# A change to a kernel

A Trainium2 kernel in raw Bass. Each change is traced through the code before it is run; then its result is given, and at the end why.

## The inputs

From the reference program:

~~~python
D_MODEL = 1024
BATCH = 1
SEQ = 256
DEPTH = 2
ATTN_HEADS = 8
HEAD_DIM = 64
ATTN_WIDTH = ATTN_HEADS * HEAD_DIM
LRU_BLOCKS = 8
LRU_BLOCK_W = 64
LRU_WIDTH = LRU_BLOCKS * LRU_BLOCK_W
MIX_WIDTH = ATTN_WIDTH + LRU_WIDTH
IN_COLS = 3 * ATTN_WIDTH + 2 * LRU_WIDTH
DILATED_PAIRS = ((128, 1), (512, 4), (2048, 16))
Q_BLOCK = 128
ROT_DIM = HEAD_DIM // 4
ROPE_THETA = 500000.0
ATTN_SCALE = 1.0 / math.sqrt(HEAD_DIM)
NEG_INF = -1e30
CONV_W = 4
LRU_C = 8.0
D_FF = 3584
N_EXPERTS = 8
TOP_K = 2
N_DENSE = (DEPTH + 1) // 2
N_MOE = DEPTH // 2
RMS_EPS = 1e-6
kernel_name = "hymba_dilated_rglru_moe_trunk"
_drawn_inputs = setup_inputs
def setup_inputs(seed: int = 0) -> dict:
    key = jax.random.key(seed)
    ks = jax.random.split(key, 26)
    f32 = jnp.float32
    def nrm(k, shape, fan_in):
        return jax.random.normal(k, shape, f32) * (fan_in ** -0.5)
    def gain(k, shape):
        return 1.0 + 0.02 * jax.random.normal(k, shape, f32)
    x = jax.random.normal(ks[0], (BATCH, SEQ, D_MODEL), f32)
    offset = jax.random.randint(ks[1], (BATCH, 1), 0, 4096, dtype=jnp.int32)
    positions = (offset + jnp.arange(SEQ, dtype=jnp.int32)[None, :]).astype(jnp.int32)
    u = jax.random.uniform(ks[2], (DEPTH, LRU_WIDTH), f32, 0.9, 0.999)
    a0 = u ** (1.0 / LRU_C)
    lru_lambda = jnp.log(a0) - jnp.log1p(-a0)
    return {
        "x": x,
        "positions": positions,
        "pre_mix_g": gain(ks[3], (DEPTH, D_MODEL)),
        "w_in": nrm(ks[4], (DEPTH, D_MODEL, IN_COLS), D_MODEL),
        "conv_w": nrm(ks[5], (DEPTH, CONV_W, LRU_WIDTH), CONV_W),
        "conv_b": 0.02 * jax.random.normal(ks[6], (DEPTH, LRU_WIDTH), f32),
        "w_rgate": nrm(ks[7], (DEPTH, LRU_BLOCKS, LRU_BLOCK_W, LRU_BLOCK_W), LRU_BLOCK_W),
        "b_rgate": 0.02 * jax.random.normal(ks[8], (DEPTH, LRU_WIDTH), f32),
        "w_igate": nrm(ks[9], (DEPTH, LRU_BLOCKS, LRU_BLOCK_W, LRU_BLOCK_W), LRU_BLOCK_W),
        "b_igate": 0.02 * jax.random.normal(ks[10], (DEPTH, LRU_WIDTH), f32),
        "lru_lambda": lru_lambda,
        "attn_out_g": gain(ks[11], (DEPTH, ATTN_WIDTH)),
        "lru_out_g": gain(ks[12], (DEPTH, LRU_WIDTH)),
        "w_out": nrm(ks[13], (DEPTH, MIX_WIDTH, D_MODEL), MIX_WIDTH),
        "post_mix_g": gain(ks[14], (DEPTH, D_MODEL)),
        "pre_ffn_g": gain(ks[15], (DEPTH, D_MODEL)),
        "post_ffn_g": gain(ks[16], (DEPTH, D_MODEL)),
        "dense_w_gate": nrm(ks[17], (N_DENSE, D_MODEL, D_FF), D_MODEL),
        "dense_w_up": nrm(ks[18], (N_DENSE, D_MODEL, D_FF), D_MODEL),
        "dense_w_down": nrm(ks[19], (N_DENSE, D_FF, D_MODEL), D_FF),
        "router_w": nrm(ks[20], (N_MOE, D_MODEL, N_EXPERTS), D_MODEL),
        "moe_w_gate": nrm(ks[21], (N_MOE, N_EXPERTS, D_MODEL, D_FF), D_MODEL),
        "moe_w_up": nrm(ks[22], (N_MOE, N_EXPERTS, D_MODEL, D_FF), D_MODEL),
        "moe_w_down": nrm(ks[23], (N_MOE, N_EXPERTS, D_FF, D_MODEL), D_FF),
    }
def setup_inputs(seed=0):
    import zlib
    import numpy as np
    out = dict(_drawn_inputs(seed))
    spreads = {}
    factors = {'b_rgate': 8.0, 'b_igate': 8.0}
    for name, (base, spread) in spreads.items():
        noise = np.random.default_rng([zlib.crc32(name.encode()), seed]).standard_normal(out[name].shape)
        drawn = base * np.exp(spread * noise) if base else spread * noise
        out[name] = __import__('jax').numpy.asarray(drawn.astype(out[name].dtype))
    for name, factor in factors.items():
        out[name] = (out[name] * factor).astype(out[name].dtype)
    return out
~~~

## The kernel

This version passes the check below. Parts that the changes do not touch are left out, as marked.

~~~python
from contextlib import ExitStack
import math
import numpy as np
import concourse.bass as bass
from concourse import mybir
F32 = mybir.dt.float32
F32R = mybir.dt.float32r
I32 = mybir.dt.int32
ALU = mybir.AluOpType
ACT = mybir.ActivationFunctionType
AX_X = mybir.AxisListType.X
P = 128
T = 256
TT = T // P
D = 1024
DK = D // P
LAYERS = 2
HEADS, DH = 8, 64
AW = HEADS * DH
LW = 512
LJ = LW // P
ROT = DH // 4
HALF = ROT // 2
TAPS = 4
FF = 3584
EXPERTS = 8
EPS = 1e-6
NEG = -1e30
SCALE = 1.0 / math.sqrt(DH)
UCOLS = 2048
HCOLS = UCOLS // 2
RING = 7
AHEAD = 7
FC = UCOLS // DK
NCH = FF // FC
FPC = FC // P
EC = 512
ENC = FF // EC
ETC = EC // P
C = 128
NCHUNK = -(-T // C)
NCAND = (NCHUNK - 1) * EXPERTS
NEXTRA = (2 * T - 1) // C
NITEM = EXPERTS + NEXTRA
assert NCHUNK == 2
IN_ORDER = [6, 7, 8, 9, 0, 1, 2, 3, 4, 5]
OUT_ORDER = [2, 3, 0, 1]
def dense_units():
    order = [("gate", 0), ("up", 0)]
    for c in range(1, NCH):
        order += [("gate", c), ("up", c), ("down", c - 1)]
    return order + [("down", NCH - 1)]
def expert_units():
    def two(kind, c):
        return [(kind, c, 0), (kind, c, 1)]
    order = two("gate", 0) + two("up", 0)
    for c in range(1, ENC):
        order += two("gate", c) + two("up", c) + two("down", c - 1)
    return order + two("down", ENC - 1)
DENSE_UNITS = dense_units()
EXPERT_UNITS = expert_units()
NEU = len(EXPERT_UNITS)
PRE = []
# ... lines 64 to 68 left out
NPRE = len(PRE)
assert NEU % RING == 0 and (2 * NEU) % AHEAD == 0
PRE_AT = {u: n for n, u in enumerate(PRE)}
PARAM_COLS = [("conv_w", LAYERS * LJ * TAPS),
# ... lines 73 to 75 left out
CONST_COLS = [("ident", P), ("tri", P), ("iota", P), ("mask", T), ("inv_freq", HALF),
              ("first", EXPERTS), ("chunk0", NCAND), ("cand_e", NCAND), ("nth", NEXTRA),
              ("row0", EXPERTS), ("row_gap", EXPERTS), ("last", EXPERTS)]
def columns(table):
    at, out = 0, {}
    for name, n in table:
        out[name] = (at, at + n)
        at += n
    return out, at
PAR, NPAR = columns(PARAM_COLS)
CON, NCON = columns(CONST_COLS)
# ... lines 87 to 89 left out
    def put(name, v):
        a, b = CON[name]
        c[:, a:b] = v
# ... lines 93 to 108 left out
PRE_MIX, ATTN, POST_MIX, PRE_FFN, POST_FFN = range(5)
def stat(layer, which, tt):
    return (layer * 5 + which) * TT + tt
def build(nc, x, positions, consts, params, gains, gate_blocks, in_units, out_units,
          dense_gate, dense_up, dense_down, moe_gate, moe_up, moe_down, out):
    with ExitStack() as ctx:
        def sb(name, shape, dt=F32):
            return ctx.enter_context(nc.sbuf_tensor(name, shape, dt))
        def sem(name):
            return ctx.enter_context(nc.semaphore(name))
# ... lines 119 to 159 left out
        cand = sb("cand", [P, 3, NCAND])
        is_cand = sb("is_cand", [P, NEXTRA, NCAND])
        cand_work = sb("cand_work", [P, NEXTRA, NCAND])
        row_gap = sb("row_gap", [P, EXPERTS])
        last_off = sb("last_off", [P, EXPERTS])
        row_at = sb("row_at", [P, EXPERTS])
        last_gate = sb("last_gate", [P, 3, TT])
        row_f = sb("row_f", [P, TT, EXPERTS])
        dest_f = sb("dest_f", [P, 2, TT])
        dest_i = sb("dest_i", [P, 2, TT], I32)
        pair_gate = sb("pair_gate", [P, 2, TT])
        u_pad = sb("u_pad", [P, LJ, T + TAPS - 1])
        extra_f = sb("extra_f", [P, 1 + NEXTRA])
        extra_i = sb("extra_i", [P, 1 + NEXTRA], I32)
        def flat(t):
            return t[:, :, :].rearrange("p a b -> p (a b)")
        v_at = hn[:, :, 0:AW]
        o_at = hn[:, :, AW:2 * AW]
        rot = flat(lru_g)[:, 0:4 * 2 * HEADS * HALF].rearrange("p (a h d) -> p a h d", a=4, d=HALF)
        masked = flat(lru_d)[:, 0:6 * P].rearrange("p (a c) -> p a c", a=2)
        probs = flat(lru_g)[:, 0:6 * P].rearrange("p (a c) -> p a c", a=2)
        probsT = flat(lru_a)[:, 0:6 * P].rearrange("p (a c) -> p a c", a=2)
        junk = flat(lru_b)
        logitsT = flat(lru_g)[:, 0:T]
        silu = flat(lru_a).rearrange("p (a c) -> p a c", a=2)
        prod = flat(lru_b).rearrange("p (a c) -> p a c", a=2)
        ye = flat(lru_d)
        pick = flat(lru_g)[:, 0:TT * C].rearrange("p (t c) -> p t c", t=TT)
        pick_g = flat(lru_g)[:, TT * C:2 * TT * C].rearrange("p (t c) -> p t c", t=TT)
        pick_gT = flat(lru_g)[:, 2 * TT * C:2 * TT * C + T]
        rows_in = hn[:, 0, :]
        y_pair = [qk, hn]
        q_hi, k_hi = act_hi, act_lo
        q_lo, k_lo = hT_lo[:, 0:LJ, :], hT_hi[:, 0:LJ, :]
        psum = ctx.enter_context(nc.psum_tensor("psum", [P, 8, 512], F32))
        ps = [psum[:, i, :] for i in range(8)]
        NORM_BANKS = (0, 1, 6, 7)
        def cc(name, a=None, b=None):
            lo, hi = CON[name]
            return con[:, lo + (a or 0):(lo + b) if b is not None else hi]
        def pc(name, i):
            lo, _ = PAR[name]
            return par[:, lo + i:lo + i + 1]
        ident = cc("ident")
        x_loaded = [sem(f"x_loaded{i}") for i in range(TT)]
        consts_loaded = sem("consts_loaded")
        params_loaded = sem("params_loaded")
        pos_loaded = sem("pos_loaded")
        pre_gain_loaded = sem("pre_gain_loaded")
        gain_loaded = sem("gain_loaded")
        blocks_loaded = [sem(f"blocks_loaded{i}") for i in range(2)]
        unit_loaded = [sem(f"unit_loaded{i}") for i in range(RING)]
        hi_ready = sem("hi_ready")
        lo_ready = sem("lo_ready")
        half_done = sem("half_done")
        cleared = sem("cleared")
        sumsq_ready = sem("sumsq_ready")
        half_sq = sem("half_sq")
        pool_chain = sem("pool_chain")
        rstd_ready = sem("rstd_ready")
        hn_ready = sem("hn_ready")
        norm_tr = sem("norm_tr")
        hT_hi_ready = sem("hT_hi_ready")
        hT_ready = sem("hT_ready")
        angles_ready = sem("angles_ready")
        cs_ready = sem("cs_ready")
        explam_ready = sem("explam_ready")
        sp_ready = sem("sp_ready")
        rw_hi_ready = sem("rw_hi_ready")
        u_evac = sem("u_evac")
        conv_ready = sem("conv_ready")
        gelu_ready = sem("gelu_ready")
        gates_mm = sem("gates_mm")
# ... lines 233 to 296 left out
        x_rows = nc.dram_tensor("x_rows", ((NITEM + 1) * C, D), F32, kind="Internal").ap()
        y_rows = nc.dram_tensor("y_rows", (NITEM * C, D), F32, kind="Internal").ap()
# ... lines 299 to 302 left out
        def _(sync):
# ... lines 304 to 308 left out
            source = {"gate": dense_gate, "up": dense_up, "down": dense_down}
            for n, (kind, layer, i) in enumerate(PRE):
                if n >= RING:
                    sync.wait_ge(lo_ready, 2 * (n - RING + 1))
# ... lines 313 to 320 left out
            def item_loads(item, expert, final=False):
                for n, (kind, c, i) in enumerate(EXPERT_UNITS):
                    sync.wait_ge(lo_ready, item * (2 * NEU) + 2 * (NPRE + n - RING + 1))
                    sync.dma_start(ring[:, (NPRE + n) % RING, :],
                                   source_e[kind][expert, 2 * c + i]).then_inc(unit_loaded[(NPRE + n) % RING], 16)
                    if (kind, c, i) == ("gate", 4, 0) and not final:
                        sync.wait_ge(scattered, 16 * 2 * TT)
                        sync.wait_ge(gathered, item * 2 + 2)
                        sync.dma_start(rows_in, x_items[item + 1]).then_inc(rows_loaded, 16)
# ... lines 330 to 338 left out
            for tt in range(TT):
                for half, ready in enumerate((x_half, x_updated)):
                    d = slice(half * 512, (half + 1) * 512)
                    sync.wait_ge(ready, TT * (2 * LAYERS - 1) + tt + 1)
# ... lines 343 to 345 left out
        def _(pool):
            pool.memset(mhalf[:, :], -0.5).then_inc(pool_chain, 1)
            n = 1
            for layer in range(LAYERS):
                for which in (PRE_MIX, ATTN, POST_MIX, PRE_FFN, POST_FFN):
                    width = AW if which == ATTN else D
                    for tt in range(TT):
                        r = stat(layer, which, tt)
                        offset = EPS
                        if which == PRE_FFN or (layer, which) == (1, PRE_MIX):
                            pool.wait_ge(half_sq, TT * (2 * layer + (which == PRE_FFN) - 1) + tt + 1)
                            pool.tensor_scalar(ms_a[:, r:r + 1], ssq_a[:, r:r + 1], 1.0 / width, EPS,
                                               ALU.mult, ALU.add).then_inc(pool_chain, 1)
# ... lines 359 to 366 left out
                        pool.tensor_tensor(rstd[:, r:r + 1], ms[:, r:r + 1], mhalf[:, :],
                                           ALU.pow).then_inc(rstd_ready, 1)
                    if (layer, which) == (0, PRE_FFN):
                        pool.memset(flat(lru_g), 0.0).then_inc(rows_zero, 1)
                    if (layer, which) == (1, PRE_FFN):
                        pool.wait_ge(y_stored, 32)
                        pool.wait_ge(dest_ready, 1)
# ... lines 374 to 385 left out
        @block.tensor
        def _(pe):
            def product(dst, stationary, moving, start, stop):
                s_hi, s_lo = stationary
                m_hi, m_lo = moving
                pe.matmul(dst, s_hi, m_hi, start=start, stop=False)
                pe.matmul(dst, s_hi, m_lo, start=False, stop=False)
                return pe.matmul(dst, s_lo, m_hi, start=False, stop=stop)
            def warm(n, bank):
                for _ in range(n):
                    pe.matmul(ps[bank], ones[:, :], ones[:, :].unsqueeze(1).to_broadcast([P, 4, P]),
                              start=True, stop=True)
            def half_at(h):
                return w_hi[:, h % AHEAD, :], w_lo[:, h % AHEAD, :]
            def cols(w, lo, n, width):
                return lambda k: tuple(v[:, k * width + lo:k * width + lo + n] for v in w)
            def hT(k, a=0, b=T):
                return hT_hi[:, k, a:b], hT_lo[:, k, a:b]
            def norm_transposes(layer, which):
                n = 2 * layer + (which == PRE_FFN)
                if n == 0:
                    pe.wait_ge(cleared, 1)
                warm(5, 0)
                if n == 0:
                    pe.wait_ge(consts_loaded, 16)
                for tt in range(TT):
                    if n > 0 and tt == 1:
                        warm(1, 2)
                    for s in range(2):
                        pe.wait_ge(hn_ready, 2 * (TT * n + tt) + s + 1)
                        for k in range(4):
                            mm = pe.transpose(ps[NORM_BANKS[2 * tt + s]][:, k * P:(k + 1) * P],
                                              hn[:, tt, (4 * s + k) * P:(4 * s + k + 1) * P], ident)
                        mm.then_inc(norm_tr, 1)
                warm(1 + (n == 0), 2)
            def norm_wait(layer, which, s):
                pe.wait_ge(hT_ready, 4 * (2 * layer + (which == PRE_FFN)) + 3 + s)
            def channels(n, bank, layer=None):
                for s in range(2):
                    if layer is not None:
                        norm_wait(layer, PRE_MIX, s)
                    pe.wait_ge(lo_ready, 2 * n + s + 1)
                    for j in range(2):
                        w = cols(half_at(2 * n + s), j * P, P, FC)
                        for k in range(4):
                            mm = product(ps[bank + j][:, 0:T], w(k), hT(4 * s + k),
                                         start=(s == 0 and k == 0), stop=(s == 1 and k == 3))
                    mm.then_inc(half_done, 1)
            def tokens(n, bank, i, halves=(0, 1)):
                for s in halves:
                    pe.wait_ge(lo_ready, 2 * n + s + 1)
                    w = cols(half_at(2 * n + s), 0, EC, EC)
                    for tt in range(TT):
                        for k in range(2):
                            kk = 4 * i + 2 * s + k
                            mm = product(ps[bank + tt], hT(kk, tt * P, (tt + 1) * P), w(k),
                                         start=(kk == 0), stop=(kk == DK - 1))
                    mm.then_inc(half_done, 1)
            def last_rows(n, stationary):
                pe.wait_ge(lo_ready, 2 * n + 2)
                for tt in range(TT):
                    for s in range(2):
                        for half in range(2):
                            w = cols(half_at(2 * n + s), half * 512, 512, D)(0)
                            mm = product(ps[2 + 2 * tt + half], stationary(s, tt), w, start=False, stop=(s == 1))
                        if tt == TT - 1:
                            mm.then_inc(half_done, 1)
                    if tt == 0:
                        mm.then_inc(tile0_done, 1)
            def mixer(layer):
                first = PRE_AT[("in", layer, 0)]
                norm_transposes(layer, PRE_MIX)
                channels(first, 0, layer)
# ... lines 459 to 493 left out
                def scores(h):
                    if h >= 2:
                        pe.wait_ge(masked_ready, HEADS * layer + h - 1)
                    lo = (h % 2) * DH
                    def q(a, b):
                        return q_hi[lo:lo + DH, h // 2, a:b], q_lo[lo:lo + DH, h // 2, a:b]
                    def k(a, b):
                        return k_hi[lo:lo + DH, h // 2, a:b], k_lo[lo:lo + DH, h // 2, a:b]
                    product(ps[h % 2][:, 0:P], q(0, P), k(0, P), start=True, stop=True)
                    product(ps[h % 2][:, P:3 * P], q(P, T), k(0, T), start=True, stop=True).then_inc(scores_ready, 1)
                def turn(h):
                    pe.wait_ge(probs_ready, HEADS * layer + h + 1)
                    if h >= 2:
                        pe.wait_ge(probsT_ready, HEADS * layer + h - 1)
                    for b in range(3):
                        mm = pe.transpose(ps[4 + h % 2][:, b * P:(b + 1) * P], probs[:, h % 2, b * P:(b + 1) * P], ident)
                    mm.then_inc(probs_tr, 1)
                def weigh(h):
                    pe.wait_ge(probsT_ready, HEADS * layer + h + 1)
                    if h == 0:
                        pe.wait_ge(v_evac, layer + 1)
                    d = slice(h * DH, (h + 1) * DH)
                    pT = probsT[:, h % 2, :]
                    pe.matmul(ps[6][:, d], pT[:, 0:P], v_at[:, 0, d], start=True, stop=True)
                    pe.matmul(ps[7][:, d], pT[:, P:2 * P], v_at[:, 0, d], start=True, stop=False)
                    pe.matmul(ps[7][:, d], pT[:, 2 * P:3 * P], v_at[:, 1, d],
                              start=False, stop=True).then_inc(pv_done, 1)
# ... lines 521 to 527 left out
                def project(n, s, k):
                    pe.wait_ge(lo_ready, 2 * n + s + 1)
                    for tt in range(TT):
                        for half in range(2):
                            w = cols(half_at(2 * n + s), half * 512, 512, D)(0)
                            mm = product(ps[2 + 2 * tt + half], hT(k, tt * P, (tt + 1) * P), w,
                                         start=(k == LJ), stop=False)
                    mm.then_inc(half_done, 1)
# ... lines 536 to 551 left out
            def dense():
                norm_transposes(0, PRE_FFN)
                for n, (kind, c) in enumerate(DENSE_UNITS):
                    n += PRE_AT[("gate", 0, 0)]
                    bank = (0, 6)[c % 2]
                    if kind == "gate" and c >= 2:
                        pe.wait_ge(prod_ready, c - 1)
                    if kind == "down":
# ... lines 560 to 565 left out
                    for s in range(2):
                        if (kind, c) == ("gate", 0):
                            norm_wait(0, PRE_FFN, s)
                        pe.wait_ge(lo_ready, 2 * n + s + 1)
                        if kind == "down":
                            f = FPC * (c % 2) + s
                            for tt in range(TT):
                                a = (act_hi[:, f, tt * P:(tt + 1) * P], act_lo[:, f, tt * P:(tt + 1) * P])
                                for half in range(2):
                                    w = cols(half_at(2 * n + s), half * 512, 512, D)(0)
                                    mm = product(ps[2 + 2 * tt + half], a, w, start=(c == 0 and s == 0),
                                                 stop=False)
                        else:
                            at = T * (kind == "up")
                            for f in range(FPC):
                                w = cols(half_at(2 * n + s), f * P, P, FC)
                                for k in range(4):
                                    mm = product(ps[bank + f][:, at:at + T], w(k), hT(4 * s + k),
                                                 start=(s == 0 and k == 0), stop=(s == 1 and k == 3))
                        mm.then_inc(half_done, 1)
            mixer(0)
            dense()
            mixer(1)
            norm_transposes(1, PRE_FFN)
            for k in range(DK):
                if k % 4 == 0:
                    norm_wait(1, PRE_FFN, k // 4)
                mm = product(ps[4][0:EXPERTS, 0:T], (rw_hi[:, k, :], rw_lo[:, k, :]), hT(k),
                             start=(k == 0), stop=(k == DK - 1))
# ... lines 595 to 608 left out
            def gather(b, bank):
                for k in range(4):
                    for tt in range(TT):
                        mm = pe.matmul(ps[bank][:, k * C:(k + 1) * C],
                                       hn[:, tt, (4 * b + k) * P:(4 * b + k + 1) * P], pick[:, tt, :],
                                       start=(tt == 0), stop=(tt == TT - 1))
                mm.then_inc(gathered, 1)
            def turn_rows(b, bank):
                for k in range(4):
                    mm = pe.transpose(ps[bank][:, k * C:(k + 1) * C], rows_in[:, (4 * b + k) * P:(4 * b + k + 1) * P],
                                      ident)
                return mm
# ... lines 621 to 627 left out
            def expert_item(item, final):
                def turn_prod(c):
                    pe.wait_ge(prod_ready, item * ENC + (NCH + c + 1))
                    for f in range(ETC):
                        mm = pe.transpose(ps[6][:, f * C:(f + 1) * C], prod[:, c % 2, f * P:(f + 1) * P], ident)
                    mm.then_inc(prod_tr, 1)
                for n, (kind, c, i) in enumerate(EXPERT_UNITS):
                    if (kind, c) == ("gate", 0):
                        pe.wait_ge(tok_ready, item * 2 + (i + 1))
                    if (kind, c, i) == ("up", c, 0) and c >= 1:
                        turn_prod(c - 1)
                    if final and (kind, c, i) == ("down", 0, 1):
                        pe.wait_ge(pick_g_ready, 1)
                        for tt in range(TT):
                            mm = pe.transpose(ps[7][:, tt * P:(tt + 1) * P], pick_g[:, tt, :], ident)
                        mm.then_inc(pick_tr, 1)
                    if (kind, c, i) == ("down", ENC - 2, 1):
# ... lines 645 to 648 left out
                        turn_prod(ENC - 1)
                    if kind == "down" and i == 0:
                        pe.wait_ge(act_ready, item * ENC + (NCH + c + 1))
                    for s in range(2):
                        h = 2 * (NPRE + n) + s
                        pe.wait_ge(lo_ready, item * (2 * NEU) + (h + 1))
                        if kind == "down":
                            f = 2 * i + s
                            a = (act_hi[:, f, (c % 2) * P:(c % 2 + 1) * P], act_lo[:, f, (c % 2) * P:(c % 2 + 1) * P])
                            for half in range(2):
                                w = cols(half_at(h), half * 512, 512, D)(0)
                                mm = product(ps[4 + half], a, w, start=(c == 0 and f == 0),
                                             stop=(c == ENC - 1 and f == ETC - 1))
                        else:
                            w = cols(half_at(h), 0, EC, EC)
# ... lines 664 to 672 left out
            pe.wait_ge(ye_ready, extras + (EXPERTS + 1))
            for o, bank in enumerate((2, 3, 6, 7)):
                tt, half = o // 2, o % 2
                pe.matmul(ps[bank], pick_gT[:, tt * P:(tt + 1) * P],
                          ye[:, half * 512:(half + 1) * 512], start=True, stop=True).then_inc(comb_ready, 1)
        @block.scalar
        def _(act):
            act.dma_start(pos_i[:, :], positions).then_inc(pos_loaded, 16)
            def load_layer(layer):
                if layer == 0:
                    act.wait_ge(cleared, 2)
                else:
                    act.wait_ge(gates_mm, LJ * layer)
                for h in range(2):
                    act.dma_start(blocks[h * 64:(h + 1) * 64, :, :, h * 64:(h + 1) * 64],
                                  gate_blocks[layer, h]).then_inc(blocks_loaded[h], 16)
                act.dma_start(gain[:, 1:3, :], gains[LAYERS * 2 + 2 * layer:LAYERS * 2 + 2 * layer + 2]
                              .partition_broadcast(P)).then_inc(gain_loaded, 16)
            def load_pre_gain(n):
                act.wait_ge(hn_ready, 2 * TT * n)
                act.dma_start(gain[:, 0, :], gains[n:n + 1].partition_broadcast(P)).then_inc(pre_gain_loaded, 16)
            split_next = [0]
            def split_hi(h, item=None):
                n = h // 2
                loaded, done = 16 * (n // RING + 1), h - AHEAD + 1
                if item is not None:
                    loaded, done = item * (16 * NEU // RING) + loaded, item * (2 * NEU) + done
                if h % 2 == 0:
                    act.wait_ge(unit_loaded[n % RING], loaded)
                if h >= AHEAD:
                    act.wait_ge(half_done, done)
                act.activation(w_hi[:, h % AHEAD, :], ring[:, n % RING, (h % 2) * HCOLS:(h % 2 + 1) * HCOLS],
                               ACT.Copy).then_inc(hi_ready, 1)
            def keep_up(units, halves=AHEAD):
                while split_next[0] < 2 * units + halves:
                    split_hi(split_next[0])
                    split_next[0] += 1
            def sumsq(r, rows):
                if r >= 1:
                    act.wait_ge(sumsq_ready, r)
                act.activation(junk[:, 0:rows.free_size()], rows, ACT.Square,
                               accum_out=ssq[:, r:r + 1]).then_inc(sumsq_ready, 1)
            def sumsq_x(layer, which):
                for tt in range(TT):
                    s = 2 * layer + (which == PRE_FFN)
# ... lines 718 to 729 left out
            def tokens_of(tt):
                return psum[:, 2 + 2 * tt:4 + 2 * tt, :].rearrange("p a b -> p (a b)")
            def norm_hi(layer, which):
                n = 2 * layer + (which == PRE_FFN)
                for b, bank in enumerate(NORM_BANKS):
                    if n == 0 and b == 2:
                        keep_up(0, 1)
                    tt, s = b // 2, b % 2
                    act.wait_ge(norm_tr, 4 * n + b + 1)
                    act.activation(hT_hi[:, 4 * s:4 * s + 4, tt * P:(tt + 1) * P],
                                   ps[bank].rearrange("p (a t) -> p a t", a=4), ACT.Copy).then_inc(hT_hi_ready, 1)
            def small_functions():
                act.wait_ge(params_loaded, 16)
                a, b = PAR["router_w"]
                act.activation(rw_hi[:, :, :], par[:, a:b].rearrange("p (k e) -> p k e", k=DK),
                               ACT.Copy).then_inc(rw_hi_ready, 1)
                act.wait_ge(angles_ready, 1)
                act.activation(cs[:, :, :, :], small[:, 2:4, :, :], ACT.Sin).then_inc(cs_ready, 1)
                act.wait_ge(explam_ready, 1)
                act.activation(sp[:, 1, :], sp[:, 0, :], ACT.Exp, scale=-1.0).then_inc(explam_ready, 1)
            sumsq_x(0, PRE_MIX)
            def mixer(layer):
# ... lines 752 to 794 left out
                act.activation(lru_b[:, 0, :], ps[0][:, 0:T], ACT.Sqrt, bias=eps[:, :],
                               scale=1.0 / LW).then_inc(rmsR_ready, 1)
                for i, (bank, hi) in enumerate(((4, q_hi), (6, k_hi))):
                    act.wait_ge(qk_tr, 4 * layer + 2 * (i + 1))
                    act.activation(hi[:, :, :],
                                   psum[:, bank:bank + 2, :].rearrange("p b (a t) -> p (b a) t", a=2),
                                   ACT.Copy).then_inc(qkT_hi_ready, 1)
                for h in range(HEADS):
# ... lines 803 to 805 left out
                    act.wait_ge(masked_ready, HEADS * layer + h + 1)
                    for tt, c in enumerate((slice(0, P), slice(P, 3 * P))):
                        ins = act.activation(probs[:, h % 2, c], masked[:, h % 2, c], ACT.Exp, scale=SCALE,
                                             bias=negmax[:, h % 2, 2 + tt:3 + tt], accum_out=den[:, h, tt:tt + 1])
# ... lines 810 to 829 left out
                sumsq(stat(layer, POST_MIX, 1), tokens_of(1))
                sumsq_x(layer, PRE_FFN)
                norm_hi(layer, PRE_FFN)
                if layer + 1 < LAYERS:
                    load_pre_gain(2 * layer + 2)
                keep_up(first + 14)
            mixer(0)
            n0 = PRE_AT[("gate", 0, 0)]
            for n, (kind, c) in enumerate(DENSE_UNITS):
                if (kind, c) == ("gate", 2):
                    act.wait_ge(rows_zero, 1)
# ... lines 841 to 864 left out
            def tok_hi(first):
                for b, bank in enumerate((7, 3)):
                    act.wait_ge(gathered, first + (b + 1))
                    act.activation(hT_hi[:, 4 * b:4 * b + 4, 0:C], ps[bank].rearrange("p (k c) -> p k c", k=4),
                                   ACT.Copy).then_inc(tok_hi_ready, 1)
# ... lines 870 to 872 left out
            def expert_item(item, final):
                def turned_hi(c):
                    act.wait_ge(prod_tr, item * ENC + (c + 1))
                    act.activation(act_hi[:, :, (c % 2) * P:(c % 2 + 1) * P], ps[6].rearrange("p (f c) -> p f c", f=ETC),
                                   ACT.Copy).then_inc(act_hi_ready, 1)
                for n, (kind, c, i) in enumerate(EXPERT_UNITS):
                    if kind == "up" and i == 1:
                        act.wait_ge(half_done, item * (2 * NEU) + 2 * (NPRE + n + 1))
                        act.activation(silu[:, c % 2, :], ps[2 * (c % 2)], ACT.Silu).then_inc(silu_ready, 1)
                    if kind == "gate" and i == 1 and c >= 1:
                        turned_hi(c - 1)
                    if (kind, c, i) == ("down", ENC - 2, 0):
                        turned_hi(ENC - 1)
                    if final and (kind, c, i) == ("gate", 1, 0):
                        act.wait_ge(y_stored, item * 16 + 32)
                        act.activation(ssq[:, 0:1], eps[:, :], ACT.Copy).then_inc(y_all, 1)
                    if final and (kind, c, i) == ("down", 0, 1):
                        act.wait_ge(pick_tr, 1)
                        act.activation(pick_gT, ps[7][:, 0:T], ACT.Copy).then_inc(pick_gT_ready, 1)
                    if not final and (kind, c, i) == ("down", ENC - 1, 0):
                        tok_hi(item * 2 + 2)
                    if (kind, c, i) == ("down", ENC - 1, 1):
# ... lines 895 to 914 left out
        def _(dve):
            links = [0]
            def link(ins):
                links[0] += 1
                ins.then_inc(dve_chain, 1)
                dve.wait_ge(dve_chain, links[0])
            split_next = [0]
            def split_lo(h, item=None):
                ready = h + 1 if item is None else item * (2 * NEU) + (h + 1)
                dve.wait_ge(hi_ready, ready)
                dve.tensor_tensor(w_lo[:, h % AHEAD, :],
                                  ring[:, (h // 2) % RING, (h % 2) * HCOLS:(h % 2 + 1) * HCOLS],
                                  w_hi[:, h % AHEAD, :].bitcast(F32), ALU.subtract).then_inc(lo_ready, 1)
            def keep_up(units, halves=AHEAD):
                while split_next[0] < 2 * units + halves:
                    split_lo(split_next[0])
                    split_next[0] += 1
            def minus(dst, value, hi):
                return dve.tensor_tensor(dst, value, hi.bitcast(F32), ALU.subtract)
# ... lines 934 to 960 left out
            def router_lo():
                dve.wait_ge(rw_hi_ready, 1)
                a, b = PAR["router_w"]
                minus(rw_lo[:, :, :], par[:, a:b].rearrange("p (k e) -> p k e", k=DK), rw_hi[:, :, :])
            la, lb = PAR["lru_lambda"]
            lam = par[:, la:lb]
            def softplus_start():
                dve.wait_ge(params_loaded, 16)
                dve.scalar_tensor_tensor(out=sp[:, 0, :], in0=lam, scalar=-1.0, in1=lam, op0=ALU.mult,
                                         op1=ALU.max).then_inc(explam_ready, 1)
            def softplus():
                dve.wait_ge(explam_ready, 2)
                link(dve.tensor_scalar(sp[:, 0, :], sp[:, 1, :], 2.0, None, ALU.add))
                link(dve.reciprocal(sp[:, 0, :], sp[:, 0, :]))
                link(dve.tensor_tensor(sp[:, 0, :], sp[:, 0, :], sp[:, 1, :], ALU.mult))
                link(dve.tensor_tensor(sp[:, 1, :], sp[:, 0, :], sp[:, 0, :], ALU.mult))
                link(dve.tensor_scalar(sp[:, 2, :], sp[:, 1, :], 1.0 / 17, None, ALU.mult))
                for m in (15, 13, 11, 9, 7, 5, 3):
                    link(dve.scalar_tensor_tensor(out=sp[:, 2, :], in0=sp[:, 2, :], scalar=1.0 / m, in1=sp[:, 1, :],
                                                  op0=ALU.add, op1=ALU.mult))
                link(dve.scalar_tensor_tensor(out=sp[:, 2, :], in0=sp[:, 2, :], scalar=1.0, in1=sp[:, 0, :],
                                              op0=ALU.add, op1=ALU.mult))
                link(dve.tensor_scalar(sp[:, 1, :], lam, -1.0, 0.0, ALU.mult, ALU.max))
                link(dve.tensor_scalar(sp[:, 1, :], sp[:, 1, :], 4.0, None, ALU.mult))
                link(dve.scalar_tensor_tensor(out=sp[:, 3, :], in0=sp[:, 2, :], scalar=8.0, in1=sp[:, 1, :],
                                              op0=ALU.mult, op1=ALU.add))
                dve.tensor_scalar(sp[:, 2, :], sp[:, 3, :], -2.0, None, ALU.mult).then_inc(sp_ready, 1)
            def normalise(layer, which):
                n = 2 * layer + (which == PRE_FFN)
                dve.wait_ge(pre_gain_loaded, 16 * (n + 1))
                for tt in range(TT):
                    r = stat(layer, which, tt)
                    dve.wait_ge(rstd_ready, r + 1)
                    for d in (slice(0, D // 2), slice(D // 2, D)):
                        dve.scalar_tensor_tensor(out=hn[:, tt, d], in0=xs[:, tt, d], scalar=rstd[:, r:r + 1],
                                                 in1=gain[:, 0, d], op0=ALU.mult, op1=ALU.mult).then_inc(hn_ready, 1)
                for b, bank in enumerate(NORM_BANKS):
                    if n == 0 and b == 2:
                        keep_up(0, 1)
                    tt, s = b // 2, b % 2
                    dve.wait_ge(hT_hi_ready, 4 * n + b + 1)
                    at = (slice(None), slice(4 * s, 4 * s + 4), slice(tt * P, (tt + 1) * P))
                    minus(hT_lo[at], ps[bank].rearrange("p (a t) -> p a t", a=4), hT_hi[at]).then_inc(hT_ready, 1)
            def post_norm(layer, which, src):
                dve.wait_ge(gain_loaded, 16 * (layer + 1))
                g = 1 + (which == POST_FFN)
                for tt in range(TT):
                    r = stat(layer, which, tt)
                    if src is from_banks:
                        dve.wait_ge(sumsq_ready, r + 1)
                    link(dve.tensor_tensor(hn[:, tt, :], src(tt), gain[:, g, :], ALU.mult))
                    dve.wait_ge(rstd_ready, r + 1)
                    for d, done in ((slice(0, 512), x_half), (slice(512, D), x_updated)):
                        dve.scalar_tensor_tensor(out=xs[:, tt, d], in0=hn[:, tt, d], scalar=rstd[:, r:r + 1],
                                                 in1=xs[:, tt, d], op0=ALU.mult, op1=ALU.add).then_inc(done, 1)
            def from_banks(tt):
                return psum[:, 2 + 2 * tt:4 + 2 * tt, :].rearrange("p a b -> p (a b)")
            def rotate(layer, tt):
                heads = qk[:, tt, :].rearrange("p (h d) -> p h d", d=DH)
                t1, t2 = heads[:, :, 0:HALF], heads[:, :, HALF:ROT]
                sin = cs[:, 0, tt, :].unsqueeze(1).to_broadcast([P, 2 * HEADS, HALF])
                cos = cs[:, 1, tt, :].unsqueeze(1).to_broadcast([P, 2 * HEADS, HALF])
                if tt > 0:
                    dve.wait_ge(rot_ready, TT * layer + tt)
                dve.tensor_tensor(rot[:, 0, :, :], t1, cos, ALU.mult)
                dve.tensor_tensor(rot[:, 1, :, :], t2, sin, ALU.mult)
                dve.tensor_tensor(rot[:, 2, :, :], t2, cos, ALU.mult)
                link(dve.tensor_tensor(rot[:, 3, :, :], t1, sin, ALU.mult))
                dve.tensor_tensor(t1, rot[:, 0, :, :], rot[:, 1, :, :], ALU.subtract)
                dve.tensor_tensor(t2, rot[:, 2, :, :], rot[:, 3, :, :], ALU.add).then_inc(rot_ready, 1)
            def mixer(layer):
                first = PRE_AT[("in", layer, 0)]
                normalise(layer, PRE_MIX)
                if layer == 0:
                    keep_up(first, 2)
                    softplus_start()
# ... lines 1037 to 1083 left out
                keep_up(first + 9)
                for i, (bank, hi, lo) in enumerate(((4, q_hi, q_lo), (6, k_hi, k_lo))):
                    dve.wait_ge(qkT_hi_ready, 2 * layer + i + 1)
                    minus(lo[:, :, :], psum[:, bank:bank + 2, :].rearrange("p b (a t) -> p (b a) t", a=2),
                          hi[:, :, :]).then_inc(qkT_ready, 1)
                def mask_head(h):
                    dve.wait_ge(scores_ready, HEADS * layer + h + 1)
                    if h >= 2:
                        dve.wait_ge(probs_ready, HEADS * layer + h - 1)
                    dve.tensor_tensor_reduce(masked[:, h % 2, 0:P], ps[h % 2][:, 0:P], cc("mask", P, T), 1.0, 3 * NEG,
                                             ALU.add, ALU.max, negmax[:, h % 2, 0:1])
                    link(dve.tensor_tensor_reduce(masked[:, h % 2, P:3 * P], ps[h % 2][:, P:3 * P], cc("mask"), 1.0,
                                                  3 * NEG, ALU.add, ALU.max, negmax[:, h % 2, 1:2]))
                    dve.tensor_scalar(negmax[:, h % 2, 2:4], negmax[:, h % 2, 0:2], -SCALE, None,
                                      ALU.mult).then_inc(masked_ready, 1)
                def turned(h):
                    dve.wait_ge(probs_tr, HEADS * layer + h + 1)
                    if h >= 2:
                        dve.wait_ge(pv_done, HEADS * layer + h - 1)
                    dve.tensor_copy(probsT[:, h % 2, :], ps[4 + h % 2][:, 0:3 * P]).then_inc(probsT_ready, 1)
# ... lines 1104 to 1147 left out
                dve.wait_ge(x_updated, TT * (2 * layer + 1))
                normalise(layer, PRE_FFN)
                keep_up(first + 14)
            mixer(0)
            n0 = PRE_AT[("gate", 0, 0)]
            for n, (kind, c) in enumerate(DENSE_UNITS):
                if kind == "up":
                    bank = (0, 6)[c % 2]
# ... lines 1156 to 1171 left out
            def col(i):
                return top[:, i, :].unsqueeze(2).to_broadcast([P, TT, EXPERTS])
            first = cc("first").unsqueeze(1).to_broadcast([P, TT, EXPERTS])
            def one_hot(logits, best, dst):
                link(dve.tensor_reduce(top[:, best, :], logits, AX_X, ALU.max))
                link(dve.tensor_tensor(lg[:, 4, :, :], logits, col(best), ALU.is_equal))
                link(dve.tensor_tensor(lg[:, 4, :, :], lg[:, 4, :, :], first, ALU.mult))
                link(dve.tensor_reduce(top[:, 4, :], lg[:, 4, :, :], AX_X, ALU.max))
                link(dve.tensor_tensor(dst, lg[:, 4, :, :], col(4), ALU.is_equal))
# ... lines 1181 to 1195 left out
            def tok_lo(first):
                for b, bank in enumerate((7, 3)):
                    dve.wait_ge(tok_hi_ready, first + (b + 1))
                    minus(hT_lo[:, 4 * b:4 * b + 4, 0:C], ps[bank].rearrange("p (k c) -> p k c", k=4),
                          hT_hi[:, 4 * b:4 * b + 4, 0:C]).then_inc(tok_ready, 1)
            def by_chunk(v):
                return v.rearrange("p (m e) -> p m e", e=EXPERTS)
# ... lines 1203 to 1238 left out
            def expert_item(item, final):
                def turned_lo(c):
                    dve.wait_ge(act_hi_ready, item * ENC + (NCH + c + 1))
                    minus(act_lo[:, :, (c % 2) * P:(c % 2 + 1) * P], ps[6].rearrange("p (f c) -> p f c", f=ETC),
                          act_hi[:, :, (c % 2) * P:(c % 2 + 1) * P]).then_inc(act_ready, 1)
                for n, (kind, c, i) in enumerate(EXPERT_UNITS):
                    if kind == "up" and i == 1:
                        dve.wait_ge(silu_ready, item * ENC + (NCH + c + 1))
                        dve.tensor_tensor(prod[:, c % 2, :], silu[:, c % 2, :], ps[2 * (c % 2) + 1],
                                          ALU.mult).then_inc(prod_ready, 1)
                    if kind == "gate" and i == 1 and c >= 1:
                        turned_lo(c - 1)
                    if (kind, c, i) == ("down", ENC - 2, 0):
                        turned_lo(ENC - 1)
                    if final and (kind, c, i) == ("gate", 1, 0):
                        last_picks()
                    if final and kind in ("gate", "up") and (c, i) == (ENC - 1, 0):
                        paired(kind == "up")
                    if not final and (kind, c, i) == ("down", ENC - 1, 0):
                        tok_lo(item * 2 + 2)
                    if final and (kind, c, i) == ("down", ENC - 1, 1):
                        dve.wait_ge(half_done, item * (2 * NEU) + 2 * (NPRE + NEU))
                        dve.tensor_copy(ye[:, 512:1024], ps[5]).then_inc(ye_ready, 1)
# ... lines 1262 to 1265 left out
            def last_picks():
                dve.tensor_tensor(last_gate[:, 0, :], lg[:, 1, :, EXPERTS - 1], pair_gate[:, 0, :], ALU.mult)
                link(dve.tensor_tensor(last_gate[:, 1, :], lg[:, 3, :, EXPERTS - 1], pair_gate[:, 1, :], ALU.mult))
                link(dve.tensor_tensor(last_gate[:, 2, :], last_gate[:, 0, :], last_gate[:, 1, :], ALU.add))
                for tt in range(TT):
                    ins = dve.tensor_scalar(pick_g[:, tt, :], cc("iota", 0, C), slot[:, tt, EXPERTS - 1:EXPERTS],
                                            last_gate[:, 2, tt:tt + 1], ALU.is_equal, ALU.mult)
                ins.then_inc(pick_g_ready, 1)
            def paired(tt):
                dve.wait_ge(y_gathered[tt], 16 * 2)
                link(dve.tensor_scalar(qk[:, tt, :], qk[:, tt, :], pair_gate[:, 0, tt:tt + 1], None, ALU.mult))
                dve.scalar_tensor_tensor(out=qk[:, tt, :], in0=hn[:, tt, :], scalar=pair_gate[:, 1, tt:tt + 1],
                                         in1=qk[:, tt, :], op0=ALU.mult, op1=ALU.add).then_inc(y_ready, 1)
# ... lines 1279 to 1289 left out
def kernel(**inputs):
# ... lines 1291 to 1294 left out
    def per_partition(v, pieces):
        return v.reshape(LAYERS, pieces, P).transpose(2, 0, 1).reshape(P, LAYERS * pieces)
# ... lines 1297 to 1300 left out
    def columns_in_units(w):
        n, _, cols = w.shape
        return keep(w.reshape(n, DK, P, cols // FC, FC).transpose(0, 3, 2, 1, 4).reshape(n, cols // FC, P, UCOLS))
    def rows_in_units(w):
        n, rows, _ = w.shape
        return keep(w.reshape(n, rows // 256, 2, P, D).transpose(0, 1, 3, 2, 4).reshape(n, rows // 256, P, UCOLS))
    def columns_in_half_units(w):
        n, _, cols = w.shape
        w = w.reshape(n, 2, 4, P, cols // EC, EC).transpose(0, 4, 1, 3, 2, 5)
        return keep(w.reshape(n, 2 * cols // EC, P, UCOLS))
    def gate_block(w):
        return w.reshape(LAYERS, LJ, 2, 64, 64).transpose(0, 2, 3, 1, 4)
# ... lines 1313 to 1331 left out
    args = {n: nc.dram_tensor(n, v.shape, mybir.dt.from_np(v.dtype), kind="ExternalInput").ap()
            for n, v in arrays.items()}
    args["out"] = nc.dram_tensor("out", (TT, P, D), F32, kind="ExternalOutput").ap()
# ... lines 1335 to 1338 left out
~~~

## The check

Each version is built for the chip and then run in the instruction-level simulator with its race detector on. The run must end, and the outputs must be finite and agree with the reference within bounds. A version can fail by a data race, a semaphore race, a deadlock, NaN or inf, wrong values, a read of memory that it has not written, or a refusal by the build. The simulator fills memory that was never written with NaN and refuses most reads of bytes that still belong to an earlier tile.

## Change 1, to the kernel above

~~~diff
--- before.py
+++ after.py
@@ -193,7 +193,7 @@
         q_lo, k_lo = hT_lo[:, 0:LJ, :], hT_hi[:, 0:LJ, :]
         psum = ctx.enter_context(nc.psum_tensor("psum", [P, 8, 512], F32))
         ps = [psum[:, i, :] for i in range(8)]
-        NORM_BANKS = (0, 1, 6, 7)
+        NORM_BANKS = (0, 6, 1, 7)
         def cc(name, a=None, b=None):
             lo, hi = CON[name]
             return con[:, lo + (a or 0):(lo + b) if b is not None else hi]
@@ -419,7 +419,7 @@
                         mm.then_inc(norm_tr, 1)
                 warm(1 + (n == 0), 2)
             def norm_wait(layer, which, s):
-                pe.wait_ge(hT_ready, 4 * (2 * layer + (which == PRE_FFN)) + 3 + s)
+                pe.wait_ge(hT_ready, 4 * (2 * layer + (which == PRE_FFN)) + 2 * (s + 1))
             def channels(n, bank, layer=None):
                 for s in range(2):
                     if layer is not None:
@@ -994,10 +994,10 @@
                     for d in (slice(0, D // 2), slice(D // 2, D)):
                         dve.scalar_tensor_tensor(out=hn[:, tt, d], in0=xs[:, tt, d], scalar=rstd[:, r:r + 1],
                                                  in1=gain[:, 0, d], op0=ALU.mult, op1=ALU.mult).then_inc(hn_ready, 1)
-                for b, bank in enumerate(NORM_BANKS):
-                    if n == 0 and b == 2:
+                for b in (0, 2, 1, 3):
+                    tt, s, bank = b // 2, b % 2, NORM_BANKS[b]
+                    if n == 0 and b == 1:
                         keep_up(0, 1)
-                    tt, s = b // 2, b % 2
                     dve.wait_ge(hT_hi_ready, 4 * n + b + 1)
                     at = (slice(None), slice(4 * s, 4 * s + 4), slice(tt * P, (tt + 1) * P))
                     minus(hT_lo[at], ps[bank].rearrange("p (a t) -> p a t", a=4), hT_hi[at]).then_inc(hT_ready, 1)
~~~

### Trace

1. The diff, in order.
   - `NORM_BANKS` becomes `(0, 6, 1, 7)`. Index 2*tt+s now puts (tt0,s1) in bank 6 and (tt1,s0) in bank 1.
   - `norm_wait` changes its `hT_ready` thresholds from 4n+3+s to 4n+2(s+1).
   - `normalise` on the vector engine visits b in the order 0, 2, 1, 3. For n=0 the `keep_up(0, 1)` moves to the visit of b=1, still the third. It touches `hT_lo`, banks 0, 1, 6, 7, `hT_hi_ready`, `hT_ready` and `lo_ready`.

2. Do the three engines agree on b, bank and slice?
   - TensorE writes `ps[NORM_BANKS[2 * tt + s]]` for b=0..3, in banks 0, 6, 1, 7, with `norm_tr` at 4n+1..4n+4.
   - ScalarE uses `enumerate(NORM_BANKS)` with `tt, s = b // 2, b % 2`. It waits `norm_tr` >= 4n+b+1 and raises `hT_hi_ready` in plain order.
   - VectorE takes `bank = NORM_BANKS[b]` with the same tt and s. For n=0 its pairs are (0, bank 0), (2, bank 1), (1, bank 6), (3, bank 7), waiting `hT_hi_ready` 1, 3, 2, 4.
   The value 2 after 3 is already met, and b=1 was done by then. `at` for b=2 is chunks 0..3, tokens 128..255, as ScalarE wrote. They agree.

3. Does the new threshold cover what the matmuls read?
   - `hT_ready` rises once per visit: 4n+1 after b=0, 4n+2 after b=2, 4n+3 after b=1, 4n+4 after b=3. The Trainium skill's TensorE page calls VectorE strict FIFO, and each increment is attached to its own subtract.
   - For s=0, `hT(4 * s + k)` reads chunks 0..3 over all 256 tokens, which are b=0 and b=2. The wait is 2 at n=0, 6 at n=1, 14 at n=3.
   - The high parts for b=0 and b=2 were complete before those subtracts, through `hT_hi_ready`.
   - For s=1 the waits are 4, 8, 16, so all four are done.
   ScalarE may still write b=3, which is chunks 4..7, disjoint from the s=0 read. Closed by `dve.wait_ge(hT_hi_ready, 4 * n + b + 1)`.

4. Can a matmul now write a bank that is still being read, since s=0 starts one subtract earlier? The Trainium skill's PSUM page makes two engines in one bank and quadrant an error.
   - `channels(first, 0, layer)` writes `ps[bank + j]`, banks 0 and 1. At 4n+2 the subtracts of b=0 (bank 0) and b=2 (bank 1) are complete, and ScalarE's reads of those banks precede them.
   - Pending reads concern banks 6 and 7.
   - Dense c=0 likewise writes banks 0 and 1 for gate and up. Banks 6 and 7 first take gate 1, after the s=1 wait in TensorE's order.
   - The router writes `ps[4]`; the trailing warm matmul writes bank 2.
   With the old bank tuple, bank 1 would have been open here; the new tuple closes that.

5. Do the transposes now reach bank 6 before an older reader leaves it? Bank 6 is written after `hn_ready` second half of tt 0.
   - At n=0 no earlier use is shown.
   - At n=1 and n=3, banks 6 and 7 held attention sums. Normalisation comes after `dve.wait_ge(x_updated, TT * (2 * layer + 1))`, which depends on the projection of those consumed sums.
   - At n=2 dense c=13 used banks 6 and 7. Its down matmuls take operands computed from those reads, and the residual and `hn` follow them.
   Bank 1 is written later than before, so it gains slack. Parts of mixer and dense are left out; the printed dependences run through `hn`.

6. Is there a cycle at n=0? ScalarE does b=0, b=1, then `split_hi(0)`, then b=2 and b=3.
   - `split_hi(0)` waits only `unit_loaded[0]` >= 16, since h=0 is below `AHEAD`; unit 0 is loaded without the `lo_ready` wait because n < `RING`.
   - VectorE does b=0, waits `hT_hi_ready` 3, does b=2, then `split_lo(0)` on `hi_ready` 1, then b=1 and b=3.
   - TensorE's transposes wait only `hn_ready`, all four raised before VectorE's loop. After `hT_ready` 2 it waits `lo_ready` 1, raised third.
   No engine waits on a later step of another.

7. Do other writes change hazard? `hT_lo` slices are disjoint per b, so their order is free among themselves. Older readers of `hT_lo` finished before the `hn` that feeds the transposes. Operands, shapes, dtypes and SBUF space are as before, and each subtract still has one PSUM input.

8. Weighing: the riskiest new access is the s=0 matmul into bank 1 at `hT_ready` 4n+2. It is closed by b=2 being the second subtract and owning bank 1. No fault was found, so the forecast is a pass; the remaining doubt is left-out code that might use `hT_ready` or these banks.

Verdict before the run: it passes the check (chance of passing: 95 in 100).

### Result

The version passed the check.

## Why change 1 passed

A near version failed with a data race:

~~~text
PsumBankConflict: PSUM bank conflict (core 0): PE WRITE(psum) and the earlier DVE READ(psum) both use PSUM bank 1, partitions 0-31, and nothing orders them: the earlier instruction is DVE instruction #12 and engine PE is only synchronized with DVE instructions through #11.
Prior Instruction I-7583 : DVE TensorTensor wait:S[hT_hi_ready]>=2 out=[dt.float32r@hT_lo_set+1024:[[2048, 128], [256, 4], [1, 128]]] in=[dt.float32@psum_set+512:[[4096, 128], [1, 512]], dt.float32@hT_hi_set+1024:[[2048, 128], [256, 4], [1, 128]]] op=AluOpType.subtract  update:S[hT_ready]++1
[cut]
~~~

From that version to this one:

~~~diff
--- before.py
+++ after.py
@@ -194,5 +194,5 @@
         psum = ctx.enter_context(nc.psum_tensor("psum", [P, 8, 512], F32))
         ps = [psum[:, i, :] for i in range(8)]
-        NORM_BANKS = (0, 1, 6, 7)
+        NORM_BANKS = (0, 6, 1, 7)
         def cc(name, a=None, b=None):
             lo, hi = CON[name]
~~~

The risk is TensorE starting the s=0 products after two subtracts instead of three. `norm_wait` now asks for `hT_ready` 4n+2, and VectorE's order `(0, 2, 1, 3)` makes those two b=0 and b=2: chunks 0..3 for both token tiles.

The s=0 group in `channels(first, 0, layer)` writes `ps[bank + j]`, banks 0 and 1. `NORM_BANKS = (0, 6, 1, 7)` gives those banks to b=0 and b=2. The subtracts still outstanding, b=1 and b=3, read banks 6 and 7. At n=1 the c=0 gate products also use banks 0 and 1; at n=3 the router writes bank 4.

The near version differs only in the tuple `(0, 1, 6, 7)`. Its message shows a subtract with `wait:S[hT_hi_ready]>=2` reading `psum_set+512`, bank 1, and writing `hT_lo_set+1024`: b=1 at n=0, then the third subtract. TensorE wrote bank 1 while ordered only through DVE #11, not #12; the product in `channels` is the likely writer. In the original kernel the threshold 4n+3 with order 0, 1, 2, 3 covered b=1.

The deciding rule, in the message and the Trainium skill's PSUM page, is that two engines' accesses to one bank and quadrant must be ordered.

The trace in hindsight. The forecast was right. Step 4 decided it: it saw that with the old tuple bank 1 would still be open at 4n+2, which is the near version's message. Steps 2 and 3 give the matching order and thresholds.

Step 6 is false where it says "TensorE's transposes wait only `hn_ready`": at n=0 they also follow `pe.wait_ge(cleared, 1)` and `pe.wait_ge(consts_loaded, 16)`. Neither wait is touched by the diff.

Step 6's `lo_ready` 1 takes `first` as 0, and the filling of `PRE` is left out. Step 5 leans on partly left-out mixer and dense code for bank 6's earlier readers. The pass settles those doubts and the unseen uses of `hT_ready` for the simulator run; nothing was run on a chip.

To carry over. When a wait on a counted semaphore is lowered because the producers were reordered, list which PSUM banks the outstanding readers still hold and check that the released matmuls write none of them, besides checking that their operands are ready.
